# A change to a kernel

A Trainium2 kernel in raw Bass. Each change is traced through the code before it is run; then its result is given, and at the end why.

## The inputs

From the reference program:

~~~python
D_MODEL = 1024
BATCH = 1
SEQ = 512
DEPTH = 1
GDN_HEADS = 8
GDN_DK = 128
GDN_DV = 128
GDN_CONV = 4
GDN_CHUNK = 64
DSA_HEADS = 8
DSA_KV_HEADS = 2
DSA_DH = 128
IDX_HEADS = 8
IDX_DIM = 64
TOPK_MAX = 256
Q_BLOCK = 128
D_FF = 2816
FFN_CONV = 3
EPS = 1e-6
GDN_QK_W = GDN_HEADS * GDN_DK
GDN_V_W = GDN_HEADS * GDN_DV
GDN_CONV_CH = 2 * GDN_QK_W + GDN_V_W
DSA_Q_W = DSA_HEADS * DSA_DH
DSA_KV_W = DSA_KV_HEADS * DSA_DH
IDX_Q_W = IDX_HEADS * IDX_DIM
IN_SPLITS = (GDN_CONV_CH, GDN_V_W, GDN_HEADS, GDN_HEADS,
             DSA_Q_W, DSA_KV_W, DSA_KV_W, IDX_Q_W, IDX_DIM, IDX_HEADS,
             D_MODEL, D_MODEL)
N_IN = GDN_CONV_CH + GDN_V_W + 2 * GDN_HEADS + DSA_Q_W + 2 * DSA_KV_W + IDX_Q_W + IDX_DIM + IDX_HEADS + 2 * D_MODEL
DEPTH_2 = 2
N_A = DEPTH_2 // 2
N_B = DEPTH_2 - N_A
RMS_EPS = 1e-6
FOX_HEADS = 16
FOX_HEAD_DIM = D_MODEL // FOX_HEADS
FOX_WIDTH = FOX_HEADS * FOX_HEAD_DIM
MLA_HEADS = 16
MLA_NOPE = 64
MLA_ROPE = 32
MLA_V = 64
def setup_inputs(seed=0):
    out = dict(first_inputs(seed))
    for name, value in second_inputs(seed + 1).items():
        if name != "x":
            out[name + "_2"] = value
    return out
def setup_inputs(seed=0):
    import zlib
    import numpy as np
    out = dict(_drawn_inputs(seed))
    spreads = {}
    factors = {'gdn_norm_g': 6.115,
     'idx_k_norm_g': 5.148,
     'branch_gate_b': 8.0,
     'norm2_g': 3.099,
     'ffn_conv_b': 2.92,
     'attn_norm_2': 4.992,
     'ffn_norm_2': 2.843,
     'kv_norm_2': 8.0,
     'ckv_norm_2': 8.0,
     'cq_norm_2': 8.0,
     'final_norm_2': 2.79}
    for name, (base, spread) in spreads.items():
        noise = np.random.default_rng([zlib.crc32(name.encode()), seed]).standard_normal(out[name].shape)
        drawn = base * np.exp(spread * noise) if base else spread * noise
        out[name] = __import__('jax').numpy.asarray(drawn.astype(out[name].dtype))
    for name, factor in factors.items():
        out[name] = (out[name] * factor).astype(out[name].dtype)
    return out
~~~

## The kernel

This version passes the check below. Parts that the changes do not touch are left out, as marked.

~~~python
from contextlib import ExitStack
import numpy as np
import concourse.bass as bass
from concourse import mybir
F32 = mybir.dt.float32
F32R = mybir.dt.float32r
BF16 = mybir.dt.bfloat16
I32 = mybir.dt.int32
ACT = mybir.ActivationFunctionType
ALU = mybir.AluOpType
AX = mybir.AxisListType.X
P = 128
# ... lines 13 to 15 left out
DT = D // P
# ... lines 17 to 19 left out
GH = 8
# ... lines 21 to 29 left out
SEGS = [("misc", 1, 8), ("gk", 8, 8), ("gq", 8, 8), ("gv", 8, 8), ("zga", 16, 8),
# ... lines 31 to 36 left out
BASE, KT, CNT = {}, {}, {}
_n = 0
for _name, _c, _k in SEGS:
    BASE[_name], CNT[_name], KT[_name] = _n, _c, _k
    _n += _c
PANELS = _n
KT_OF = [k for _, c, k in SEGS for _ in range(c)]
# ... lines 44 to 65 left out
XR, YR, YH, SQ, NROW, NTMP, NHI = {}, {}, {}, {}, {}, {}, {}
# ... lines 67 to 70 left out
    NROW[_name], NTMP[_name], NHI[_name] = _row, _tmp, _hi
# ... lines 72 to 86 left out
def build(nc, I, out):
    with ExitStack() as ctx:
# ... lines 89 to 93 left out
        xh, xl = sb("xh", [P, DT, T], F32R), sb("xl", [P, DT, T], F32R)
        yh = sb("yh", [P, DT, T], F32R)
        yh_at = nc.sbuf_base - 4 * DT * T
        yl = sb("yl", [P, DT, T], F32R)
# ... lines 98 to 106 left out
        rrow = sb("rrow", [P, T])
# ... lines 108 to 116 left out
        pb = [ctx.enter_context(nc.psum_tensor(f"bank{i}", [P, T], F32)) for i in range(8)]
# ... lines 118 to 152 left out
        n_ms, n_ev, n_pw, n_dg, n_row = (sem("norm_" + n) for n in ("sums", "mean", "rsqrt", "diag", "row"))
        n_tmp, n_hi = sem("norm_scaled"), sem("norm_hi")
        f_ready, gate_mul = sem("qkv_silu"), sem("gate_multiplied")
        gate_silu, prod_done, yh_done = sem("gate_silu"), sem("products_gated"), sem("y_hi")
        s_out = sem("stored")
        block = ctx.enter_context(nc.Block())
        def wait(eng, s, v, base=0):
            if isinstance(v, int) and v <= 0:
                return
            eng.wait_ge(s, v + base if base else v)
# ... lines 163 to 170 left out
        def load(sp, seg, after=None):
# ... lines 172 to 179 left out
        def split_hi(act, n, half, par, kt):
            act.wait_ge(w_raw[par], (half + 1) * 16)
            cols = slice(0, kt * P)
            if n in PARTED:
                act.wait_ge(p_mm, PARTED.index(n) + 1)
                act.activation(wh[:, par, 0:CUT * P], raw[:, par, 0:CUT * P], ACT.Copy).then_inc(p_hi, 1)
                cols = slice(CUT * P, kt * P)
            wait(act, mm_done, n - 1)
            act.activation(wh[:, par, cols], raw[:, par, cols], ACT.Copy).then_inc(w_hi, 1)
        def split_lo(dve, n, half, par, kt):
            dve.wait_ge(w_hi, n + 1)
            cols = slice(CUT * P if n in PARTED else 0, kt * P)
            dve.tensor_tensor(wl[:, par, cols], raw[:, par, cols], wh[:, par, cols].bitcast(F32),
                              ALU.subtract).then_inc(w_lo, 1)
# ... lines 194 to 267 left out
        def slice_k(pe, n, par, k, kt, hi, lo, tile0, free=None):
            weights_ready(pe, n, k)
            if k == 0:
                wait(pe, out_free, n - 1 if free is None else free)
            w, x, bank = B(k), tile0 + k, pb[par]
            pe.matmul(bank[:, :], wh[:, par, w], hi[:, x, :], start=(k == 0), stop=False)
            pe.matmul(bank[:, :], wh[:, par, w], lo[:, x, :], start=False, stop=False)
            last = pe.matmul(bank[:, :], wl[:, par, w], hi[:, x, :], start=False, stop=(k == kt - 1))
            if k == kt - 1:
                last.then_inc(mm_done, 1)
            elif k == CUT - 1 and n + 2 in PARTED:
                last.then_inc(p_mm, 1)
# ... lines 280 to 286 left out
        def sum_squares(pool, name, cnt):
            for t in range(cnt):
                m = SQ[name] + t
                pool.wait_ge(sq_done, m + 1)
                if t == 0:
                    wait(pool, n_ms, NROW[name])
# ... lines 293 to 296 left out
        def row_of(pe, bank):
            for b in range(NB):
                m = pe.matmul(bank[:, B(b)], rowT[:, b:b + 1].broadcast_to([P, P]), ident, start=True, stop=True)
            return m
# ... lines 301 to 309 left out
        def norm_pe_row(pe, name):
            if name == "final1":
                pe.wait_ge(n_dg, 1)
                pe.matmul(pb[6][:, :], ones, diag[:, :], start=True, stop=True).then_inc(n_row, 1)
                return
            pe.wait_ge(n_pw, NROW[name] + 1)
            row_of(pe, pb[6]).then_inc(n_row, 1)
        def norm_dve(dve, name, src, dim, gain, between=None):
            cnt, dst, own = NORMS[name]
            if own:
# ... lines 320 to 324 left out
                dve.wait_ge(n_row, n)
# ... lines 326 to 335 left out
        def norm_act(act, name):
# ... lines 337 to 339 left out
            for t in range(cnt):
                act.wait_ge(n_tmp, NTMP[name] + t + 1)
                act.activation(hi[:, t0 + t, :], tmpb[:, t % 2, :], ACT.Copy).then_inc(n_hi, 1)
# ... lines 343 to 345 left out
        def late_hi(act, name, t, src, gain=None):
            hi, _, _, _, t0 = late_place(name)
            act.activation(tile_of(hi, t + t0 if t0 else t), src, ACT.Copy, scale=V(gain or name, t)).then_inc(n_hi, 1)
        def late_lo(dve, name, t, src, gain=None):
# ... lines 350 to 354 left out
            dve.scalar_tensor_tensor(out=tile_of(lo, tt), in0=src, scalar=V(gain or name, t),
                                     in1=tile_of(hi, tt).bitcast(F32), op0=ALU.mult, op1=ALU.subtract).then_inc(rdy, 1)
        def late_pe(pe, name):
            return {(0, 4): lambda: norm_pe(pe, name, row=False), (0, 7): lambda: norm_pe_row(pe, name)}
        def late_pool(pool, name):
            pool.wait_ge(n_ev, NROW[name] + 1)
# ... lines 361 to 365 left out
        def late_row(dve, name, dst):
            dve.wait_ge(n_row, NROW[name] + 1)
# ... lines 368 to 406 left out
        def copy_out(eng, dst, off=0):
            def post(n, t, q, r, bank):
# ... lines 409 to 411 left out
                eng.activation(tile_of(dst, t + off if off else t), bank[:, :], ACT.Copy).then_inc(out_free, 1)
# ... lines 413 to 431 left out
        def hidden_dve(dve, l, ch, norm=None):
            first, _ = PAIRS[ch]
            side = {0: 0, 1: FT}
            def post(n, t, q, r, bank):
# ... lines 436 to 444 left out
                dve.tensor_tensor(scaled, bank[:, :], rrow[:, :], ALU.mult).then_inc(out_free, 1)
# ... lines 446 to 457 left out
        def hidden_act(act, l, ch):
            first, cnt = PAIRS[ch]
            def product_hi(q):
                act.wait_ge(prod_done, q + (HIDDEN_BEFORE[l] + first + 1))
                act.activation(tile_of(yh, q), pr, ACT.Copy).then_inc(yh_done, 1)
# ... lines 463 to 476 left out
        def hidden_pool(pool, l, ch):
            first, cnt = PAIRS[ch]
            def body(q):
                pool.wait_ge(yh_done, q + (YH[l] + first + 1))
                pool.tensor_tensor(tile_of(yl, q), pr, tile_of(yh, q).bitcast(F32), ALU.subtract).then_inc(y_ready, 1)
# ... lines 482 to 513 left out
        ALONE = 5
        ZGA = BASE["zga"]
        PAIR0 = [ZGA + ALONE, ZGA + ALONE + 2, ZGA + ALONE + 5, ZGA + ALONE + 8]
# ... lines 517 to 633 left out
        def conv_act(act):
            for m in range(ZGA + ALONE):
                split_hi(act, m + 2, (m + 2) // 2, m % 2, 8)
                if m == 0:
                    act.wait_ge(mm_done, 1)
                    act.activation(misc, pb[0][:, :], ACT.Copy).then_inc(out_free, 1)
# ... lines 640 to 686 left out
                if m in (11, 19):
                    act.wait_ge(g_cr, 1 + (m == 19))
                    act.activation(rowsR[0:8, 2 * (m == 19), :], pb[6][0:8, :], ACT.Copy).then_inc(g_rh, 1)
# ... lines 690 to 701 left out
        def gate_act(act, n):
            t, second = gate_tile(n)
            act.wait_ge(mm_done, n + 1)
            if second:
                wait(act, g_gm, t - 1)
                act.activation(gtmp[t % 2], pb[n % 2][:, :], ACT.Sigmoid, bias=V("gba", t)).then_inc(out_free, 1)
            else:
                act.wait_ge(g_qk, t + 1)
                act.activation(kF[:, t, :], pb[n % 2][:, :], ACT.Silu).then_inc(out_free, 1)
# ... lines 711 to 715 left out
        def conv_dve(dve):
            for m in range(ZGA + ALONE):
# ... lines 718 to 749 left out
                three = lambda ap: ap.rearrange("p (a b) -> p a b", b=GH)
# ... lines 751 to 817 left out
        def gdn_masks(pool, i, lv):
            for s in range(2):
                wait(pool, g_y, 4 * (i - 1) + 2 * lv + s + 1)
                pool.tensor_tensor(blk(bm_[lv][s]), blk(aA[:, 2 * i + s, :]), rep(M(f"lev{LV[lv]}"), NB), ALU.mult).then_inc(g_bm, 1)
# ... lines 822 to 847 left out
        def gdn_pe(pe):
            pe.wait_ge(g_att, GH)
            pe.wait_ge(g_cons, 24)
            for i in range(GITER):
                for lv, l in enumerate(LV):
# ... lines 853 to 864 left out
                    for s in range(2):
# ... lines 866 to 870 left out
                        mm4(pe, b[2], bm_[lv][s], t0_[s]).then_inc(g_y, 1)
                    pair_fill(pe, i, 3 * lv + 1)
                    for s in range(2):
                        hd, b, n = 2 * i + s, gbanks(s), 4 * i + 2 * lv + s + 1
                        pe.wait_ge(g_ys, n)
                        if lv == 0:
# ... lines 877 to 881 left out
                    pair_fill(pe, i, 3 * lv + 2)
# ... lines 883 to 909 left out
        def gdn_act(act):
            def gate(n):
                split_hi(act, n + 2, n // 2 + 1, n % 2, 8)
                gate_act(act, n)
            for i in range(GITER):
                three = pair_panels(i) == 3
                for lv in range(2):
# ... lines 917 to 929 stand in the diff
                    act.activation(uu[s], b[2][:, :], ACT.Copy).then_inc(g_uws, 1)
                    act.wait_ge(g_uw, hd * 2 + 2)
                    wait(act, g_ot, 2 * i)
                    act.activation(ww[s], b[0][:, :], ACT.Copy, scale=-1.0).then_inc(g_uws, 1)
                gate(PAIR0[i] + three)
# ... lines 935 to 938 left out
                gate(PAIR0[i] + 1 + three)
# ... lines 940 to 946 left out
        def gdn_dve(dve):
            def gate(n):
                split_lo(dve, n + 2, n // 2 + 1, n % 2, 8)
                gate_dve(dve, n)
            for i in range(GITER):
                three = pair_panels(i) == 3
                if i > 0:
                    gdn_out(dve, i - 1)
                for lv, l in enumerate(LV):
                    for s in range(2):
                        hd, b = 2 * i + s, gbanks(s)
                        dve.wait_ge(g_z, 4 * i + 2 * lv + s + 1)
                        odd = half_of(tT[hd % 4], l, 1)
                        dve.tensor_tensor(odd, odd, packed(b[1][:, 0:256], l), ALU.subtract).then_inc(g_tu, 1)
                    if lv == 0 and three:
                        gate(PAIR0[i])
# ... lines 963 to 1011 left out
        d_vt, d_vr, d_vh, d_vl, d_s, d_m, d_e, d_n, d_pt, d_th, d_tl, d_o, d_y = (
            sem("att_" + n) for n in "v_turned v_raw v_hi v_lo logits maxima exps normalised turned turned_hi "
# ... lines 1014 to 1058 left out
        def index_act(act):
            for p in range(17):
# ... lines 1061 to 1064 left out
                if p == 3:
                    act.wait_ge(i_key, 2)
                    act.wait_ge(i_z, 2)
                    for half in range(2):
                        rows = slice(64 * half, 64 * half + 64)
                        act.activation(ikh[rows, half, :], ikn[rows, :], ACT.Copy).then_inc(i_kh, 1)
# ... lines 1071 to 1078 left out
                if 1 <= p < 5:
                    act.activation(iqh[:, p - 1, :], pb[n % 2][:, :], ACT.Copy).then_inc(i_qh, 1)
                else:
                    if p in (0, 5):
                        act.wait_ge(out_free, n)
                    act.activation(projected(p), pb[n % 2][:, :], ACT.Copy).then_inc(out_free, 1)
                if p == 12:
                    for g in range(2):
                        act.wait_ge(d_vt, g + 1)
                        act.activation(vraw[g], pb[5 + g][:, :], ACT.Copy).then_inc(d_vr, 1)
                        act.activation(vD[:, 0, :, B(g)], blk(pb[5 + g][:, :]), ACT.Copy).then_inc(d_vh, 1)
        def index_pool(pool):
# ... lines 1091 to 1094 left out
            pool.wait_ge(n_ev, NROW["ikn"] + 1)
# ... lines 1096 to 1112 left out
        def index_dve(dve):
            for p in range(7):
                n = IDX + p
                if p == 1:
                    dve.wait_ge(i_mean, 1)
                    dve.tensor_tensor(xc, DS[:, 16, :], pb[4][:, :], ALU.subtract).then_inc(i_key, 1)
# ... lines 1119 to 1247 left out
        def dsa_act(act):
            for h_ in range(-1, 9):
                p, c = dsa_p[(h_ + 1) % 2], (h_ + 1) % 2
                def exps(j):
                    act.wait_ge(d_m, 3 * h_ + 4 + j)
                    for i in GROUPS[j]:
                        at, col_ = p[:, POFF[i]:POFF[i] + (i + 1) * P], slice(COL[i], COL[i] + 1)
                        m = act.activation(at, at, ACT.Exp, bias=dm[:, c, col_], scale=-1.0, accum_out=ds_[:, c, col_])
                    m.then_inc(d_e, 1)
                def turned(t):
                    bank, c0, w = TURNED[t]
                    act.wait_ge(d_pt, 3 * h_ + t + 1)
                    act.activation(pTd[:, 0, c0:c0 + w], bank, ACT.Copy).then_inc(d_th, 1)
# ... lines 1261 to 1271 left out
                if h_ >= 1:
                    act.wait_ge(gate_mul, h_)
                    act.activation(yh[:, h_ - 1, :], sgb[h_ - 1], ACT.Copy).then_inc(yh_done, 1)
# ... lines 1275 to 1321 left out
        def dsa_pool(pool):
            for h_ in range(0, 10):
# ... lines 1324 to 1327 left out
                if h_ >= 2:
                    t = h_ - 2
                    pool.wait_ge(yh_done, t + 1)
                    pool.tensor_tensor(yl[:, t, :], sgb[t], yh[:, t, :].bitcast(F32), ALU.subtract).then_inc(y_ready, 1)
# ... lines 1332 to 1337 left out
        h_qk, h_ql, h_kb = (sem("fox_" + n) for n in "qk_hi q_lo kb".split())
# ... lines 1339 to 1349 left out
        def decay_dve(dve, step):
            if step == 0:
                dve.wait_ge(out_free, BASE["ff"] + 1)
# ... lines 1353 to 1358 left out
            if step == 2:
# ... lines 1360 to 1367 left out
                dve.scalar_tensor_tensor(out=dec_lo[R16, :], in0=frow[R16, :], scalar=-8.0, in1=dec_hi[R16, :].bitcast(F32),
                                         op0=ALU.mult, op1=ALU.subtract).then_inc(f_1, 1)
# ... lines 1370 to 1385 left out
        h_s, h_m, h_e, h_n, h_t, h_th, h_tl, h_o, h_y = d_s, d_m, d_e, d_n, d_pt, d_th, d_tl, d_o, d_y
        h_hot, h_b, h_f = (sem("heads_" + n) for n in "one_hot lower_half y_lo".split())
# ... lines 1388 to 1392 left out
        class Heads:
# ... lines 1394 to 1404 left out
            def panel(self, h_):
                if self.name == "mla" and h_ == 0:
                    return BASE["uqa"]
                if h_ >= 16:
                    return BASE[self.nxt] + h_ - 16
                return BASE["uqb"] + h_ - 1 if self.name == "mla" else BASE["fqk"] + h_
# ... lines 1411 to 1414 left out
        FOX = Heads("fox", 8, 0.125, None, None, vF_, fox_p,
# ... lines 1416 to 1425 left out
        def heads_pe(pe, A):
            def panel_slices(some):
                for hp, k in some:
# ... lines 1429 to 1431 left out
                    else:
                        pe.wait_ge(h_f, A.first // 2 + k - 3)
                        slice_k(pe, n, n % 2, k, 8, yh, yl, 0)
            def dots(h_):
                g = A.first + h_
                pe.wait_ge(out_free, (BASE["uv1"] if A.name == "mla" and h_ == 0 else A.panel(h_)) + 1)
                if A.name == "fox":
# ... lines 1439 to 1441 left out
                    pe.wait_ge(h_kb, 3 * h_ + 3)
# ... lines 1443 to 1452 left out
            def turn(h_, t):
                g, p = A.first + h_, A.p[h_ % 2]
                if t == 0:
                    pe.wait_ge(h_n, g + 1)
# ... lines 1457 to 1494 left out
        def project_act(act, h_):
            c = h_ % 3
            act.wait_ge(out_free, FOX.panel(h_) + 1)
            if h_ >= 3:
                act.wait_ge(h_s, 3 * (FOX.first + h_) - 6)
            act.activation(QA[LO, c, :], qk[LO, :], ACT.Copy).then_inc(h_qk, 1)
            act.activation(KA[HI64, c, :], qk[HI64, :], ACT.Copy).then_inc(h_qk, 1)
        def project_dve(dve, h_):
            dve.wait_ge(h_qk, 2 * h_ + 1)
            dve.tensor_tensor(QA[HI64, h_ % 3, :], qk[LO, :], QA[LO, h_ % 3, :].bitcast(F32), ALU.subtract).then_inc(h_ql, 1)
        def project_pool(pool, h_):
            c = h_ % 3
            pool.drain()
            pool.wait_ge(h_qk, 2 * h_ + 2)
            pool.tensor_tensor(KB_[c][LO, :], qk[HI64, :], KA[HI64, c, :].bitcast(F32), ALU.subtract).then_inc(h_kb, 1)
            pool.drain()
            pool.tensor_copy(KA[LO, c, :], KA[HI64, c, :]).then_inc(h_kb, 1)
            pool.drain()
            pool.tensor_copy(QB[LO, c, :], QA[LO, c, :]).then_inc(h_kb, 1)
            pool.drain()
        def heads_act(act, A):
            for h_ in range(-1, 17):
                g = A.first + h_
                p, c = A.p[(h_ + 1) % 2], (h_ + 1) % 2
                def exps(j):
                    act.wait_ge(h_m, 3 * (g + 1) + j + 1)
                    for i in GROUPS[j]:
                        at, col = p[:, POFF[i]:POFF[i] + (i + 1) * P], slice(COL[i], COL[i] + 1)
                        m = act.activation(at, at, ACT.Exp, bias=hm[:, c, col], scale=-1.0, accum_out=hs[:, c, col])
                    m.then_inc(h_e, 1)
                def turned(t):
# ... lines 1526 to 1545 stand in the diff
                    turned(1)
                if h_ + 1 < 16:
# ... lines 1548 to 1556 stand in the diff
                    act.wait_ge(h_y, g)
                    act.activation(yh[:, h_ // 2 - 1, :], A.y[(h_ // 2 - 1) % 2], ACT.Copy).then_inc(yh_done, 1)
        def project(dve, A, h_):
            n = A.panel(h_)
            bank = pb[n % 2]
            dve.wait_ge(mm_done, n + 1)
            if A.name == "mla":
                if h_ >= 3:
                    dve.wait_ge(h_s, 3 * (A.first + h_) - 6)
# ... lines 1566 to 1572 stand in the diff
            for h_ in range(-1, 17):
                g, c = A.first + h_, (h_ + 1) % 2
                p = A.p[c]
                def low(t):
                    bank, w = ((5, 512), (6, 512), (5, 256))[t]
                    dve.wait_ge(h_th, 3 * g + t + 1)
                    dve.tensor_tensor(A.lo[t][:, 0:w], pb[bank][:, 0:w], A.hi[t][:, 0:w].bitcast(F32), ALU.subtract)\
                        .then_inc(h_tl, 1)
                def halves():
                    p_, s = (h_ - 1) // 2, (h_ - 1) % 2
                    dve.wait_ge(h_b, g - 8)
                    if s == 0 and p_ >= 2:
                        dve.wait_ge(h_f, A.first // 2 + p_ - 5)
                    dve.tensor_tensor(A.y[p_ % 2][HALF[s], :], pb[7][HALF[0], :], A.tmp[HALF[0], :], ALU.add).then_inc(h_y, 1)
                def scaled():
# ... lines 1588 to 1593 left out
                    m.then_inc(h_n, 1)
                if A.name == "mla" and h_ + 2 < 16:
                    project(dve, A, h_ + 2)
                for j, group in enumerate(GROUPS):
# ... lines 1598 to 1602 left out
                            m = dve.tensor_tensor_reduce(p[:, POFF[i]:POFF[i] + (i + 1) * P], spot(i), causal[:, (3 - i) * P:T],
                                                         -A.scale, -FILL, ALU.add, ALU.min, hm[:, c, COL[i]:COL[i] + 1])
                        m.then_inc(h_m, 1)
                    if j == (2 if A.name == "fox" else 0) and h_ >= 1:
# ... lines 1607 to 1621 stand in the diff
            if h_ >= 3:
                pool.wait_ge(h_s, 3 * (FOX.first + h_) - 6)
            pool.drain()
            pool.tensor_copy(QB[HI64, h_ % 3, :], mats[HI64, MO["hot"], h_:h_ + 1].broadcast_to([64, T])).then_inc(h_hot, 1)
            pool.drain()
        def fox_zeros(pool):
            pool.wait_ge(n_ms, NROW["final1"] + 2)
# ... lines 1629 to 1632 left out
        def heads_pool(pool, A):
            if A.name == "fox":
                for h_ in range(3):
                    one_hot(pool, h_)
# ... lines 1637 to 1652 stand in the diff
            pe.wait_ge(w_lo, n + 1)
            par = n % 2
            order = [(k, b) for k in range(2) for b in range(NB)] if first and not last else \
                [(k, b) for b in range(NB) for k in range(2)]
            for k, b in order:
# ... lines 1658 to 1662 left out
                pe.matmul(pb[banks[b]][:, :], xh[:, x + k, B(b)], wh[:, par, w], start=first and k == 0, stop=False)
                pe.matmul(pb[banks[b]][:, :], xh[:, x + k, B(b)], wl[:, par, w], start=False, stop=False)
                m = pe.matmul(pb[banks[b]][:, :], xl[:, x + k, B(b)], wh[:, par, w], start=False, stop=last and k == 1)
# ... lines 1666 to 1672 left out
        def v_hi_act(act, A, n, half, banks, col=None):
            if A.name == "fox":
                act.wait_ge(n_dg, 1)
            for b in range(NB):
# ... lines 1677 to 1680 left out
                act.activation(v_tile(A, b, half, 0), by_head(pb[banks[b]][:, :]), ACT.Copy,
                               scale=1.0 if col is None else col[:, b:b + 1]).then_inc(v_hi, 1)
        def v_lo_dve(dve, A, n, half, banks, col=None):
            for b in range(NB):
                dve.wait_ge(v_hi, VH_BEFORE[A.name] + 4 * half + b + 1)
                hi, lo, src = v_tile(A, b, half, 0).bitcast(F32), v_tile(A, b, half, 1), by_head(pb[banks[b]][:, :])
                if col is None:
                    m = dve.tensor_tensor(lo, src, hi, ALU.subtract)
                else:
                    m = dve.scalar_tensor_tensor(out=lo, in0=src, scalar=col[:, b:b + 1], in1=hi, op0=ALU.mult,
                                                 op1=ALU.subtract)
                m.then_inc(out_free if A.name == "fox" or b == NB - 1 else v_lo, 1)
        V_BEFORE, VH_BEFORE = {"fox": 0, "mla": 6}, {"fox": 0, "mla": 8}
# ... lines 1694 to 1725 left out
        def _(sp):
# ... lines 1727 to 1732 left out
            for t in (0, 1, 2, 3, 6, 4, 5, 7):
                if t < 6:
                    sp.wait_ge(n_tmp, NTMP["final2"] + t + 1)
                else:
                    sp.wait_ge(n_pw, NROW["final2"] + 1 + t - 5)
# ... lines 1738 to 1740 left out
        def _(pool):
# ... lines 1742 to 1756 left out
            for t in range(8):
                m = SQ["c2dn"] + 2 * t
                for k, total in ((0, ssq[:, :]), (1, ssq2)):
                    pool.wait_ge(sq_done, m + k + 1)
                    if t == 0:
                        wait(pool, n_ms, NROW["final1"])
# ... lines 1763 to 1766 left out
            for k, name in enumerate(("final1", "an0")):
                pool.wait_ge(n_ev, NROW[name] + 1)
# ... lines 1769 to 1782 left out
            pool.wait_ge(n_pw, NROW["cqn"] + 1)
# ... lines 1784 to 1794 left out
            pool.wait_ge(n_dg, 3)
            for t in (6, 7):
                pool.wait_ge(n_hi, NHI["final2"] + t + 1)
                pool.tensor_tensor(h[:, t, :], gained[:, t, :], rrow[:, :], ALU.mult).then_inc(n_pw, 1)
        @block.scalar
        def _(act):
# ... lines 1801 to 1807 left out
            act.activation(identb[:, :], ident, ACT.Copy).then_inc(s_maskb, 1)
            act.activation(maskTb[:, :], M("maskT"), ACT.Copy).then_inc(s_maskb, 1)
            act.activation(selR[0:8, :, :], ident[0:8, 0:8].unsqueeze(2).broadcast_to([8, GH, P]), ACT.Copy).then_inc(g_sel, 1)
# ... lines 1811 to 1833 left out
            split_hi(act, BASE["fqk"] + 2, BASE["fqk"] // 2 + 1, BASE["fqk"] % 2, 8)
            act.wait_ge(f_3, 1)
            project_act(act, 0)
            heads_act(act, FOX)
            split_and(act, split_hi, "fo", square_h(act, "fo", "fn0"))
            act.dma_start(posi, I["pos"].broadcast_to([P, T])).then_inc(s_pos, 16)
            for ch in range(3):
                hidden_act(act, "s", ch)
                split_and(act, split_hi, f"s{ch}dn", square_h(act, "s2dn", "kvn") if ch == 2 else None)
# ... lines 1843 to 1845 left out
            def kva_post(n, t, q, r, bank):
                if t < 2:
                    act.wait_ge(mm_done, BASE["kva"])
                    for k in range(4 * t, 4 * t + 4):
                        late_hi(act, "an1", k, h[:, k, :])
            split_and(act, split_hi, "kva", kva_post)
            act.wait_ge(out_free, BASE["kva"] + 3)
            act.wait_ge(mm_done, BASE["kva"] + 3)
# ... lines 1854 to 1856 left out
            act.activation(kM[HI64, 0, :], pb[2][HI64, :], ACT.Copy).then_inc(r_k0, 1)
            def dq_post(n, t, q, r, bank):
                if t == 4:
                    for k in range(2):
                        act.wait_ge(c_n, k + 1)
                        act.activation(xh[:, k, :], ckr[:, k, :], ACT.Copy).then_inc(c_hi, 1)
# ... lines 1863 to 1865 left out
            split_and(act, split_hi, "dq", dq_post)
            def uk_post(n, t, q, r, bank):
                for o in range(NB):
                    k_tile_wait(act, n, t, o)
                    act.activation(kM[LO, 8 * t + 2 * o, :], pb[KB[t][o]][LO, :], ACT.Copy).then_inc(k_ea, 1)
            split_and(act, split_hi, "uk", uk_post)
            split_and(act, split_hi, "uv0", lambda n, t, q, r, bank: v_hi_act(act, MLA, n, 0, VB0))
            split_and(act, split_hi, "uqa", None)
            split_and(act, split_hi, "uv1", lambda n, t, q, r, bank: v_hi_act(act, MLA, n, 1, VB0))
            heads_act(act, MLA)
            split_and(act, split_hi, "mo", square_h(act, "mo", "fn1"))
            def m2dn_act(n, t, q, r, bank):
                act.wait_ge(out_free, n + 1)
                square(act, "m2dn", t, r, h[:, t, :])
                act.activation(gained[:, t, :], h[:, t, :], ACT.Copy, scale=V("final2", t)).then_inc(n_hi, 1)
# ... lines 1881 to 1888 stand in the diff
                dve.wait_ge(first_sq, t + 1)
                if t == 0:
                    dve.tensor_copy(ssq[:, :], kF[:, 0, :]).then_inc(first_sum, 1)
                else:
# ... lines 1893 to 1896 left out
            split_lo(dve, 0, 0, 0, KT_OF[0])
            late_row(dve, "norm1", rrow[:, :])
            for t in range(DT + 1):
                if t < DT:
                    if t >= 2:
                        dve.wait_ge(x_ready, t - 1)
                    dve.scalar_tensor_tensor(out=tmpb[:, t % 2, :], in0=h[:, t, :], scalar=V("norm1", t), in1=rrow[:, :],
                                             op0=ALU.mult, op1=ALU.mult).then_inc(n_tmp, 1)
                if t >= 1:
                    dve.wait_ge(n_hi, t)
                    dve.tensor_tensor(xl[:, t - 1, :], tmpb[:, (t - 1) % 2, :], xh[:, t - 1, :].bitcast(F32),
                                      ALU.subtract).then_inc(x_ready, 1)
            split_lo(dve, 1, 0, 1, KT_OF[1])
# ... lines 1910 to 1922 left out
            dve.wait_ge(n_ms, NROW["final1"] + 2)
            dve.tensor_scalar(ra_, pb[7][:, 0:NB], 1.0 / D, EPS, ALU.mult, ALU.add).then_inc(n_ev, 1)
            dve.wait_ge(n_pw, NROW["final1"] + 1)
# ... lines 1926 to 1930 left out
            dve.wait_ge(n_pw, NROW["an0"] + 1)
            dve.tensor_tensor(rb2, ra_, rb2, ALU.mult)
            dve.drain()
            dve.tensor_tensor(blk(diag[:, :]), rep(ident, NB), bc(rb2, P), ALU.mult).then_inc(n_dg, 1)
# ... lines 1935 to 1937 left out
            def fv0_post(n, t, q, r, bank):
                if t == 0:
                    late_row(dve, "final1", rrow[:, :])
                    dve.tensor_tensor(blk(diag[:, :]), rep(ident, NB), bc(ra_, P), ALU.mult).then_inc(n_dg, 1)
                if t == 2:
                    dve.wait_ge(n_row, NROW["final1"] + 2)
                if t >= 2:
                    final_h(t - 2)
                if t == 3:
                    v_lo_dve(dve, FOX, n, 0, VB, rb2)
            split_and(dve, split_lo, "fv0", fv0_post)
            def ff_post(n, t, q, r, bank):
                dve.wait_ge(mm_done, n + 1)
                dve.tensor_tensor(frow, bank[:, :], rrow[:, :], ALU.mult).then_inc(out_free, 1)
            split_and(dve, split_lo, "ff", ff_post)
            decay_dve(dve, 0)
            def fv1_post(n, t, q, r, bank):
                if t < 2:
                    decay_dve(dve, t + 1)
                final_h(t + 2)
                if t < 2:
                    final_h(6 + t)
# ... lines 1960 to 1967 stand in the diff
            split_and(dve, split_lo, "fo", add_to_h(dve, "fn0"), True)
            late_mean(dve, "fn0", D)
            for ch in range(3):
                hidden_dve(dve, "s", ch, "fn0" if ch == 0 else None)
# ... lines 1972 to 1975 left out
            def kva_post(n, t, q, r, bank):
                if t == 0:
                    late_row(dve, "kvn", rrow[:, :])
                    dve.wait_ge(r_cs, 1)
                    dve.tensor_tensor(rt, cs, rrow[:, :], ALU.mult)
                    dve.wait_ge(out_free, n)
                dve.wait_ge(mm_done, n + 1)
                if t < 2:
                    dve.tensor_tensor(ckr[:, t, :], bank[:, :], rrow[:, :], ALU.mult).then_inc(out_free, 1)
# ... lines 1985 to 1991 left out
            def dq_post(n, t, q, r, bank):
# ... lines 1993 to 2000 left out
                if t == 4:
                    for k in range(2):
                        dve.wait_ge(c_hi, k + 1)
                        dve.tensor_tensor(xl[:, k, :], ckr[:, k, :], xh[:, k, :].bitcast(F32), ALU.subtract)\
# ... lines 2005 to 2019 left out
            dve.wait_ge(n_row, NROW["cqn"] + 1)
# ... lines 2021 to 2023 left out
            split_and(dve, split_lo, "uqa", lambda n, t, q, r, bank: project(dve, MLA, 0))
# ... lines 2025 to 2031 left out
            dve.wait_ge(n_ms, NROW["final2"] + 1)
            dve.tensor_scalar(rowT[:, :], pb[7][:, 0:NB], 1.0 / D, EPS, ALU.mult, ALU.add)
            dve.drain()
            dve.wait_ge(n_ms, NROW["final2"] + 2)
# ... lines 2036 to 2041 stand in the diff
        @block.tensor
        def _(pe):
            pe.wait_ge(s_const, 32)
            pe.wait_ge(first_sum, DT)
            for b in range(NB):
# ... lines 2047 to 2052 left out
            for t in range(GBF):
                for k in range(8):
                    slice_k(pe, GB + t, (GB + t) % 2, k, 8, xh, xl, 0)
            dsa_pe(pe)
            products(pe, "wout", yh, yl, first=2)
            for ch in range(3):
                products(pe, f"c{ch}up", xh, xl, ready=(x_ready, XR["norm2"]), between=late_pe(pe, "norm2") if ch == 0 else None)
# ... lines 2060 to 2066 left out
            def row_r1():
                pe.wait_ge(n_dg, 2)
                pe.matmul(pb[7][:, :], ones, diag[:, :], start=True, stop=True).then_inc(n_row, 1)
            for t in range(4):
                token_products(pe, BASE["fv0"] + t, 2 * t, t == 0, t == 3, VB, None, (x_ready, XR["an0"] + 2 * t))
# ... lines 2072 to 2077 left out
            for k in range(8):
                slice_k(pe, BASE["ff"], BASE["ff"] % 2, k, 8, xh, xl, 0, BASE["fv0"])
            for t in range(4):
                token_products(pe, BASE["fv1"] + t, 2 * t, t == 0, t == 3, VB,
                               lambda b: pe.wait_ge(out_free, BASE["fv0"] + b + 1))
# ... lines 2083 to 2089 stand in the diff
                products(pe, f"s{ch}up", xh, xl, ready=(x_ready, XR["fn0"]), between=late_pe(pe, "fn0") if ch == 0 else None)
                products_down(pe, f"s{ch}dn", lambda k: (y_ready, YR["s"] + PAIRS[ch][0] + k + 1))
            products(pe, "kva", xh, xl, ready=(x_ready, XR["kvn"]), between=late_pe(pe, "kvn"))
            def k_rope():
                pe.wait_ge(out_free, BASE["kva"] + 3)
                pe.matmul(pb[2][:, :], M("ropesel"), rt, start=True, stop=True).then_inc(r_kr, 1)
            products(pe, "dq", yh, yl, ready=(y_ready, YR["an1"]),
# ... lines 2097 to 2100 left out
            for t in range(2):
                n = BASE["uk"] + t
                pe.wait_ge(w_lo, n + 1)
                for o in range(NB):
                    if t == 1 and o < 2:
                        pe.wait_ge(out_free, BASE["uk"])
# ... lines 2107 to 2110 left out
                    for k in range(2):
                        w = B(2 * o + k)
                        pe.matmul(bank, wh[:, n % 2, w], xh[:, k, :], start=(k == 0), stop=False)
                        pe.matmul(bank, wh[:, n % 2, w], xl[:, k, :], start=False, stop=False)
                        m = pe.matmul(bank, wl[:, n % 2, w], xh[:, k, :], start=False, stop=(k == 1))
# ... lines 2116 to 2120 left out
            def freed_by_k(b):
                if b % 2 == 0:
                    pe.wait_ge(k_ev, 3 + 3 * (b // 2))
                else:
                    pe.wait_ge(out_free, BASE["uk"] + 1 + b // 2)
                pe.wait_ge(k_ea, (3, 4, 7, 8)[b])
            def freed_by_v(b):
                if b < NB - 1:
                    pe.wait_ge(v_lo, b + 1)
                else:
                    pe.wait_ge(out_free, BASE["uv0"] + 1)
            token_products(pe, BASE["uv0"], 0, True, True, VB0, freed_by_k)
            for k in range(6):
                pe.wait_ge(x_ready, XR["cqn"] + k + 1)
                slice_k(pe, BASE["uqa"], BASE["uqa"] % 2, k, 6, xh, xl, 2)
            token_products(pe, BASE["uv1"], 0, True, True, VB0, freed_by_v)
            for k in range(6):
                slice_k(pe, BASE["uqb"], BASE["uqb"] % 2, k, 6, xh, xl, 2)
            pe.wait_ge(r_kall, 15)
            heads_pe(pe, MLA)
            products(pe, "mo", yh, yl, first=2)
            for ch in range(3):
                products(pe, f"m{ch}up", xh, xl, ready=(x_ready, XR["fn1"]), between=late_pe(pe, "fn1") if ch == 0 else None)
# ... lines 2144 to 2146 left out
                m = pe.matmul(pb[7][:, b:b + 1], ssq[:, B(b)], ones[:, 0:1], start=True, stop=True)
            m.then_inc(n_ms, 1)
            pe.wait_ge(sq_done, SQ["m2dn"] + 8)
            for b in range(NB):
# ... lines 2151 to 2158 stand in the diff
def _rows(w):
    k = w.shape[0] // (2 * P)
    return np.ascontiguousarray(w.reshape(k, 2, P, T).transpose(0, 2, 1, 3)).reshape(k, P, 2 * T)
def _columns(v):
# ... lines 2163 to 2200 left out
        for ch, (first, cnt) in enumerate(PAIRS):
# ... lines 2202 to 2204 left out
    r.update(fqk=f[:, 0:2048].reshape(D, 2, 16, 64).transpose(0, 2, 1, 3).reshape(D, 2048), ff=_spread([(0, f[:, 3072:])]),
             fo=a["fox_w_o_2"][0])
# ... lines 2207 to 2259 left out
~~~

## The check

Each version is built for the chip and then run in the instruction-level simulator with its race detector on. The run must end, and the outputs must be finite and agree with the reference within bounds. A version can fail by a data race, a semaphore race, a deadlock, NaN or inf, wrong values, a read of memory that it has not written, or a refusal by the build. The simulator fills memory that was never written with NaN and refuses most reads of bytes that still belong to an earlier tile. The race detector takes semaphore waits and drains, with what follows from them, as order. Queue order serves between TensorE's matmuls and transposes, except in the row-tile case below; on another engine it does not order a compute instruction's write after an earlier compute instruction's read, whatever the distance. It also counts as data races, when nothing orders them, two engines on one PSUM bank and 32-partition quadrant, reads included; two matmuls from different row tiles of one tiling mode into one bank and quadrant; and two Pool instructions in which different Q7 cores both read or both write the same 16 partitions, the cores being counted from each operand's start partition. A wait on an engine's compute instruction covers its earlier compute instructions. Most reads of SBUF or PSUM bytes last written under another tensor's name are refused, padding included.

## Change 1, to the kernel above

~~~diff
--- before.py
+++ after.py
@@ -917,13 +917,16 @@
                     for s in range(2):
                         act.wait_ge(g_t0, 4 * i + 2 * lv + s + 1)
                         act.activation(t0_[s], gbanks(s)[0][:, :], ACT.Copy).then_inc(g_t0s, 1)
+                    if lv == 1 and three:
+                        n = PAIR0[i]
+                        split_hi(act, n + 2, n // 2 + 1, n % 2, 8)
                     for s in range(2):
                         act.wait_ge(g_y, 4 * i + 2 * lv + s + 1)
                         if lv == 0:
                             wait(act, g_oss, 2 * i)
                         act.activation(yy[s], gbanks(s)[2][:, :], ACT.Copy).then_inc(g_ys, 1)
-                    if lv == 0 and three:
-                        gate(PAIR0[i])
+                    if lv == 1 and three:
+                        gate_act(act, PAIR0[i])
                 for s in range(2):
                     hd, b = 2 * i + s, gbanks(s)
                     act.wait_ge(g_uw, hd * 2 + 1)
@@ -1526,20 +1529,26 @@
                     bank, w = ((5, 512), (6, 512), (5, 256))[t]
                     act.wait_ge(h_t, 3 * g + t + 1)
                     act.activation(A.hi[t][:, 0:w], pb[bank][:, 0:w], ACT.Copy).then_inc(h_th, 1)
+                def next_panel():
+                    if h_ + 4 < 18:
+                        n = A.panel(h_ + 4)
+                        split_hi(act, n, n // 2, n % 2, KT_OF[n])
+                fox = A.name == "fox"
+                early = fox and h_ < 13
+                if fox and h_ >= 0:
+                    next_panel()
                 if h_ >= 1:
                     act.wait_ge(h_o, g)
                     wait(act, h_y, g - 1)
                     act.activation(A.tmp[HALF[0], :], pb[7][HALF[1], :], ACT.Copy).then_inc(h_b, 1)
-                early = A.name == "fox" and h_ + 2 < 16
-                if early:
+                if fox and h_ + 2 < 16:
                     project_act(act, h_ + 2)
+                if not fox or h_ < 0:
+                    next_panel()
+                if h_ + 1 < 16:
                     exps(0)
-                    exps(1)
-                elif h_ + 1 < 16:
-                    if h_ + 4 < 18:
-                        n = A.panel(h_ + 4)
-                        split_hi(act, n, n // 2, n % 2, KT_OF[n])
-                    exps(0)
+                    if early:
+                        exps(1)
                 if 0 <= h_ < 16:
                     wait(act, h_o, g)
                     turned(0)
@@ -1548,9 +1557,6 @@
                     if not early:
                         exps(1)
                     exps(2)
-                if early and h_ + 4 < 18:
-                    n = A.panel(h_ + 4)
-                    split_hi(act, n, n // 2, n % 2, KT_OF[n])
                 if 0 <= h_ < 16:
                     turned(2)
                 if h_ >= 2 and h_ % 2 == 0:
@@ -1566,7 +1572,8 @@
                 dve.tensor_tensor(A.q[h_ % 3], bank[:, :], cs, ALU.mult).then_inc(out_free, 1)
             else:
                 wait(dve, h_qk, 2 * h_)
-                wait(dve, h_kb, 3 * h_)
+                if h_ >= 1:
+                    dve.wait_ge(h_kb, 3 * h_ - 2)
                 wait(dve, h_ql, h_)
                 dve.tensor_tensor(qk, bank[:, :], rrow[:, :], ALU.mult).then_inc(out_free, 1)
         def heads_dve(dve, A):
@@ -1607,15 +1614,20 @@
                         halves()
                 if A.name == "fox" and h_ + 2 < 16:
                     project_dve(dve, h_ + 2)
+                low_first = A.name == "mla" or h_ >= 13
                 if 0 <= h_ < 16:
                     low(0)
                     low(1)
-                    if A.name == "mla" or h_ >= 13:
+                    if low_first:
                         low(2)
                 if h_ + 1 < 16:
                     scaled()
-                if 0 <= h_ < 13 and A.name == "fox":
+                if 0 <= h_ < 16 and not low_first:
                     low(2)
+                if h_ == 16:
+                    dve.wait_ge(h_f, A.first // 2 + 3)
+                    dve.wait_ge(yh_done, YH[{"fox": "foxo", "mla": "mlao"}[A.name]] + 8)
+                    dve.tensor_tensor(yl[:, 7, :], A.y[1], yh[:, 7, :].bitcast(F32), ALU.subtract).then_inc(h_f, 1)
                 if A.name == "fox" and h_ + 3 < 16:
                     project(dve, A, h_ + 3)
         def one_hot(pool, h_):
@@ -1637,16 +1649,21 @@
                 decay_pool(pool)
                 project_pool(pool, 0)
             for h_ in range(-1, 17):
-                if A.name == "fox" and h_ + 2 < 16:
+                if A.name == "fox" and h_ < 0:
                     project_pool(pool, h_ + 2)
                 if h_ + 4 < 18:
                     n = A.panel(h_ + 4)
                     pool.wait_ge(w_lo, n)
                     split_lo(pool, n, n // 2, n % 2, KT_OF[n])
+                if A.name == "fox" and 0 <= h_ and h_ + 2 < 16:
+                    project_pool(pool, h_ + 2)
                 if A.name == "fox" and 0 <= h_ and h_ + 3 < 16:
                     one_hot(pool, h_ + 3)
-                if h_ >= 2 and h_ % 2 == 0:
-                    t = h_ // 2 - 1
+                lag = 0 if A.name == "fox" else 1
+                if h_ - lag in range(2, 15, 2):
+                    t = (h_ - lag) // 2 - 1
+                    if t == 6:
+                        pool.wait_ge(h_n, A.first + 16)
                     pool.wait_ge(yh_done, YH[{"fox": "foxo", "mla": "mlao"}[A.name]] + t + 1)
                     pool.tensor_tensor(yl[:, t, :], A.y[t % 2], yh[:, t, :].bitcast(F32), ALU.subtract).then_inc(h_f, 1)
         def token_products(pe, n, x, first, last, banks, freed=None, ready=None):
@@ -1881,8 +1898,6 @@
             for ch in range(3):
                 hidden_act(act, "m", ch)
                 split_and(act, split_hi, f"m{ch}dn", m2dn_act if ch == 2 else None)
-            act.wait_ge(n_row, NROW["final2"] + 2)
-            act.activation(rrow[:, :], pb[5][:, :], ACT.Copy).then_inc(n_dg, 1)
         @block.vector
         def _(dve):
             for t in range(DT):
@@ -1960,8 +1975,8 @@
                 if t == 3:
                     v_lo_dve(dve, FOX, n, 1, VB, rb2)
             split_and(dve, split_lo, "fv1", fv1_post)
+            project(dve, FOX, 0)
             split_lo(dve, BASE["fqk"] + 2, BASE["fqk"] // 2 + 1, BASE["fqk"] % 2, 8)
-            project(dve, FOX, 0)
             project_dve(dve, 0)
             project(dve, FOX, 1)
             heads_dve(dve, FOX)
@@ -2036,6 +2051,7 @@
             dve.scalar_tensor_tensor(out=rowT[:, :], in0=pb[4][:, 0:NB], scalar=1.0 / D, in1=rowT[:, :],
                                      op0=ALU.mult, op1=ALU.add).then_inc(n_ev, 1)
             dve.wait_ge(n_row, NROW["final2"] + 1)
+            dve.tensor_copy(rrow[:, :], pb[6][:, :]).then_inc(n_dg, 1)
             for t in range(6):
                 dve.wait_ge(n_hi, NHI["final2"] + t + 1)
                 dve.tensor_tensor(h[:, t, :], gained[:, t, :], pb[6][:, :], ALU.mult).then_inc(n_tmp, 1)
@@ -2083,7 +2099,7 @@
             for t in range(2):
                 n = BASE["fqk"] + t
                 for k in range(8):
-                    slice_k(pe, n, n % 2, k, 8, xh, xl, 0, BASE["ff"] + 1 + 4 * t)
+                    slice_k(pe, n, n % 2, k, 8, xh, xl, 0, BASE["ff"] + 1)
             heads_pe(pe, FOX)
             products(pe, "fo", yh, yl, first=2)
             for ch in range(3):
@@ -2151,8 +2167,7 @@
                 m = pe.matmul(pb[4][:, b:b + 1], sqb[:, 1, B(b)], ones[:, 0:1], start=True, stop=True)
             m.then_inc(n_ms, 1)
             pe.wait_ge(n_pw, NROW["final2"] + 1)
-            for bank in (6, 5):
-                row_of(pe, pb[bank]).then_inc(n_row, 1)
+            row_of(pe, pb[6]).then_inc(n_row, 1)
 def _panels(w):
     k, n = w.shape
     return np.ascontiguousarray(w.reshape(k // P, P, n // P, P).transpose(2, 1, 0, 3)).reshape(n // P, P, -1)
~~~

### Trace

1. Hunks in diff order.
- `gdn_act`: for three-panel iterations, split and gate of PAIR0[i] move from lv 0 to lv 1, around the `yy` copies.
- `heads_act`: FOX `next_panel` goes to the start of h_>=0. `early` ends at 13 instead of 14.
- `project`: the `h_kb` wait becomes 3*h_-2.
- `heads_dve`: DVE forms yl tile 7.
- `heads_pool`: split before project; tiles 0..6 only; MLA lag 1; `h_n` wait at tile 6.
- End: `rrow` copied by DVE from pb[6], where ACT copied it from pb[5].
- `project(dve, FOX, 0)` goes ahead of the split of fqk+2.
- fqk+1 waits `out_free` at ff+1, not ff+5.
- PE builds one final row instead of two.

2. GDN: can DVE and ACT block each other? DVE still calls `gate(PAIR0[i])` at lv 0, after both `g_tu` increments. Its `split_lo` needs ACT's `split_hi`, which now follows the lv-1 `g_t0` waits. On the printed lines, PE's lv-1 t0 needs T as updated at lv 0 (incremented before the gate), and the y after it needs Pool's masks, which wait on the previous iteration's `g_y`. Nothing visible there needs DVE past its gate. `gate_act` follows `yy`, which waits lv-1 `g_y`; that needs `g_t0s`, which ACT posts before the split.

3. PE's fills: with n = PAIR0[i], panel n+2 waits `out_free` n+1, now posted after lv-1 `yy`. A fill containing that panel ahead of lv-1 y would deadlock. The body of `pair_fill` is left out. The visible calls are numbered 3*lv+1 and 3*lv+2. Slot 4 follows lv-1 y. Were panel n+2 to start there, PE would wait for `yy` and `gate_act`, neither of which needs slot 4. Panel n was already needed by ACT at lv 0 before, so `mm_done` n+1 arrives in time. No fault is shown, though the deciding lines are unseen.

4. FOX `next_panel`: at h_=0 ACT splits panel 4 and needs panels through 2 finished. At h_=13 it splits panel 17 (nxt+1) and needs through 15. DVE's `project(h_+3)` at the end of its iteration h_ suggests that PE iteration h_ computes panel h_+3, so panel h_+2 belongs to PE iteration h_-1. That panel's weights come from Pool at h_-2 and its free bank from `project(h_)` at h_-3. ACT's next action already waits `h_o` >= g, which is also PE's iteration h_-1. MLA uses the same loop and performs the same split before `exps(0)`. At h_=-1 panel 3 needs only panels 0 and 1, computed before `heads_pe`. PE's slice placement is left out, but no cycle appears.

5. `early` at h_=13: `exps(1)` now follows `turned(1)`. DVE at 13 already takes low(0), low(1), low(2), then `scaled`. Maxima precede the lows, and the exps need only `h_m`; `turned` needs `h_t`, whose input was normalised at iteration 12. This is the order of h_=14, and it closes.

6. `project` with `h_kb` >= 3*h_-2: which Pool operations read `qk`? Only the first of the three, `pool.tensor_tensor(KB_[c][LO, :], qk[HI64, :], ...)`. For head h_-1 it is increment 3(h_-1)+1 = 3h_-2. ACT's reads are covered by `h_qk` 2h_, DVE's own by `h_ql` h_. For h_=1 the value is 1; for h_=15 it is 43. Exact.

7. Pool order: at h_>=0 `split_lo` of panel h_+4 precedes `project_pool(h_+2)`. Its hi half is first in ACT's iteration, before `project_act(h_+2)`, so the two engines agree. PE dots(h_+1) uses the projection Pool made at h_-1. Do different Q7 cores meet on the same partitions? `project_pool` and `one_hot` each begin and end with `pool.drain()`, so the full-width split before and tile operation after are fenced.

8. Tiles: FOX takes t=0..6 at h_=2..14, MLA at 3..15. `halves` for p_ waits relative `h_f` p_-1, hence tile p_-2, which MLA makes at iteration 2p_-1, ahead of DVE's 2p_+1. The p_=7 halves need only tile 5, so the tile-6 wait does not feed back. That wait, `h_n` >= A.first+16, is reached by `scaled` at DVE iteration 14; it needs exps and turns of that iteration, all before the yh tile-6 copy in ACT order or independent of Pool. PE's k=6 slice could never run earlier than that copy either.

9. Tile 7 on DVE at h_=16: halves(16) raises `h_y`; ACT waits `h_y` >= g and writes yh tile 7; DVE waits for eight `yh_done`. That orders DVE's own writes of A.y[1] before its read through ACT's wait. `h_f` >= first//2+3 is relative 7, so DVE's increment is ordered after Pool's seven and makes 8, PE's value for k=7. FOX leaves `h_f` at 8 and MLA's base is 12-4 = 8. Later A.y and yl writers come after PE's k=7 wait and subsequent `mm_done`. Both inputs are full-width SBUF, so same quadrant.

10. fqk startup: ff is one panel and fv1 four, so fqk+1 has ff's parity and bank, freed by `out_free` ff+1. Could VB contain that bank? The earlier ff call waits only for counts before fv0 and the t=0 fqk call only ff+1, so such a clash would already exist for both parities. VB's definition is unseen. DVE's `project(0)` needs panel fqk, whose weights were split during fv1; fqk+2 is not needed for it. ACT's `split_hi(fqk+2)` waits only panel fqk. V remains complete before dots, since project(0) follows the fv1 posts.

11. Ending: PE posts `n_row` once; the NROW+2 waiter was removed with ACT's copy. DVE waits +1, reads pb[6] and writes `rrow`; bank 6 then has only DVE on it. `n_dg` was raised twice in FOX, so this is the third, matching Pool's `wait_ge(n_dg, 3)`. Earlier DVE reads of `rrow` in the m layers precede products that PE consumed before `n_row`, so the overwrite is ordered. The values are the same row.

12. The riskiest new access is DVE's yl tile 7, closed by `dve.wait_ge(yh_done, ...+ 8)` and the `h_f` wait. The residual risk is a deadlock through the unseen slot tables of steps 3 and 4. The printed lines support a forecast that the version passes.

Verdict before the run: it passes the check (chance of passing: 80 in 100).

### Result

The version passed the check. It also gave the right result on a Trainium2 chip.

## Why change 1 passed

A near version failed with a data race:

~~~text
PsumBankConflict: PSUM bank conflict (core 0): DVE READ(bank6) and the earlier Activation READ(bank6) both use PSUM bank 6, partitions 0-31, and nothing orders them: the earlier instruction is Activation instruction #1378 and engine DVE is only synchronized with Activation instructions through #1376.
Prior Instruction I-4834 : ACT Activation wait:S[norm_row]>=11 out=[dt.float32@b_rrow_set:[[512, 128], [1, 512]]] in=[dt.float32@bank6_set:[[512, 128], [1, 512]], 0, 1, 0] func=ActivationFunctionType.Copy  update:S[norm_diag]++1
[cut]
~~~

From that version to this one:

~~~diff
--- before.py
+++ after.py
@@ -1899,6 +1899,4 @@
                 hidden_act(act, "m", ch)
                 split_and(act, split_hi, f"m{ch}dn", m2dn_act if ch == 2 else None)
-            act.wait_ge(n_row, NROW["final2"] + 1)
-            act.activation(rrow[:, :], pb[6][:, :], ACT.Copy).then_inc(n_dg, 1)
         @block.vector
         def _(dve):
@@ -2054,4 +2052,5 @@
                                      op0=ALU.mult, op1=ALU.add).then_inc(n_ev, 1)
             dve.wait_ge(n_row, NROW["final2"] + 1)
+            dve.tensor_copy(rrow[:, :], pb[6][:, :]).then_inc(n_dg, 1)
             for t in range(6):
                 dve.wait_ge(n_hi, NHI["final2"] + t + 1)
~~~

The final row is where the passing version could most easily have broken. After change 1, PE builds it once: `row_of(pe, pb[6]).then_inc(n_row, 1)`. DVE waits for `n_row`, then runs `dve.tensor_copy(rrow[:, :], pb[6][:, :]).then_inc(n_dg, 1)` and six `tensor_tensor` multiplies that read `pb[6]`. All reads of bank 6 at this point are on one engine, so no two engines meet in the bank. Pool takes the row from `rrow` after `pool.wait_ge(n_dg, 3)`.

The near version left the copy on ACT: `act.activation(rrow[:, :], pb[6][:, :], ACT.Copy)`, gated by the same `n_row` event as DVE's multiplies. Its message names that pair exactly: a DVE read and an Activation read of bank6, partitions 0-31, with DVE synchronised through Activation #1376 while the copy is #1378. Both are reads of the same data, but the rule, stated by the check and by the Trainium skill's PSUM page, counts two engines on one bank and quadrant as a collision, reads included. The kernel before change 1 avoided it by giving ACT its own copy of the row in `pb[5]`. The fix moves the copy to DVE instead.

The trace in hindsight. The forecast was right. Step 11 decided it: "bank 6 then has only DVE on it". It names the arrangement whose absence broke the near version, though the last step ranked the yl tile 7 access as riskiest instead. Steps 3 and 4 rested on left-out lines (`pair_fill`, PE's slice placement), and step 10 on the unseen `VB`; the passing run settles those doubts for deadlock and for a bank clash, and the chip run agrees on the values.

To carry over. When a change drops a duplicate PSUM row so that two consumers share one bank, check that every reader of that bank is on one engine or ordered by a wait, because two reads on different engines in one bank and quadrant collide too.
